# A change to a kernel

A Trainium2 kernel in Tile. Each change is traced through the code before it is run; then its result is given, and at the end why.

## The inputs

From the reference program:

~~~python
D_MODEL = 1024
BATCH = 1
SEQ = 1024
DEPTH = 1
CHUNK = 64
N_META = 16
ATTN_HEADS = 8
ATTN_HEAD_DIM = 64
ATTN_WIDTH = ATTN_HEADS * ATTN_HEAD_DIM
Q_BLOCK = 128
SSM_WIDTH = 512
SSM_GROUP = 16
SSM_GROUPS = SSM_WIDTH // SSM_GROUP
SSM_STATE = 64
D_FF = 2816
CONV_WIDTH = 3
RMS_EPS = 1e-6
SPLITS = (ATTN_WIDTH, 2 * ATTN_WIDTH, 3 * ATTN_WIDTH, 3 * ATTN_WIDTH + ATTN_HEADS,
          3 * ATTN_WIDTH + ATTN_HEADS + SSM_WIDTH)
IN_WIDTH = 3 * ATTN_WIDTH + ATTN_HEADS + SSM_WIDTH + 2 * D_MODEL
kernel_name = "hybrid_fox_s5_convffn_meta"
_drawn_inputs = setup_inputs
def setup_inputs(seed: int = 0) -> dict:
    key = jax.random.key(seed)
    ks = jax.random.split(key, 24)
    f32 = jnp.float32
    n = lambda k, shape, s: jax.random.normal(k, shape, f32) * s
    L = DEPTH
    log_dt = jax.random.uniform(ks[13], (L, SSM_GROUPS), f32, math.log(1e-3), math.log(1e-1))
    lam_im = jnp.broadcast_to(math.pi * jnp.arange(SSM_STATE, dtype=f32), (L, SSM_GROUPS, SSM_STATE))
    return {
        "x": jax.random.normal(ks[0], (BATCH, SEQ, D_MODEL), f32),
        "meta_tokens": n(ks[1], (N_META, D_MODEL), 1.0),
        "norm_mix_g": 1.0 + n(ks[2], (L, D_MODEL), 0.02),
        "w_in": n(ks[3], (L, D_MODEL, IN_WIDTH), D_MODEL ** -0.5),
        "b_forget": 2.0 + n(ks[4], (L, ATTN_HEADS), 0.5),
        "w_attn_out": n(ks[5], (L, ATTN_WIDTH, D_MODEL), ATTN_WIDTH ** -0.5),
        "ssm_lambda_re": -0.5 + n(ks[6], (L, SSM_GROUPS, SSM_STATE), 0.01),
        "ssm_lambda_im": lam_im + n(ks[7], (L, SSM_GROUPS, SSM_STATE), 0.01),
        "ssm_b_re": n(ks[8], (L, SSM_GROUPS, SSM_STATE, SSM_GROUP), (2 * SSM_GROUP) ** -0.5),
        "ssm_b_im": n(ks[9], (L, SSM_GROUPS, SSM_STATE, SSM_GROUP), (2 * SSM_GROUP) ** -0.5),
        "ssm_c_re": n(ks[10], (L, SSM_GROUPS, SSM_GROUP, SSM_STATE), SSM_STATE ** -0.5),
        "ssm_c_im": n(ks[11], (L, SSM_GROUPS, SSM_GROUP, SSM_STATE), SSM_STATE ** -0.5),
        "ssm_d": n(ks[12], (L, SSM_WIDTH), 1.0),
        "ssm_log_dt": log_dt,
        "w_glu": n(ks[14], (L, SSM_WIDTH, 2 * D_MODEL), SSM_WIDTH ** -0.5),
        "w_o": n(ks[15], (L, D_MODEL, D_MODEL), D_MODEL ** -0.5),
        "norm_ffn_g": 1.0 + n(ks[16], (L, D_MODEL), 0.02),
        "w_ffn_up": n(ks[17], (L, D_MODEL, 2 * D_FF), D_MODEL ** -0.5),
        "ffn_conv_w": n(ks[18], (L, CONV_WIDTH, 2 * D_FF), CONV_WIDTH ** -0.5),
        "ffn_conv_b": n(ks[19], (L, 2 * D_FF), 0.01),
        "w_ffn_down": n(ks[20], (L, D_FF, D_MODEL), D_FF ** -0.5),
        "norm_final_g": 1.0 + n(ks[21], (D_MODEL,), 0.02),
    }
def setup_inputs(seed=0):
    import zlib
    import numpy as np
    out = dict(_drawn_inputs(seed))
    spreads = {}
    factors = {'norm_mix_g': 6.29,
     'ssm_lambda_re': 8.0,
     'ssm_lambda_im': 2.953,
     'ssm_b_re': 4.144,
     'ssm_b_im': 4.179,
     'ssm_c_re': 4.199,
     'ssm_c_im': 4.172,
     'ssm_log_dt': 3.037,
     'norm_ffn_g': 4.012,
     'ffn_conv_b': 8.0,
     'norm_final_g': 2.747}
    for name, (base, spread) in spreads.items():
        noise = np.random.default_rng([zlib.crc32(name.encode()), seed]).standard_normal(out[name].shape)
        drawn = base * np.exp(spread * noise) if base else spread * noise
        out[name] = __import__('jax').numpy.asarray(drawn.astype(out[name].dtype))
    for name, factor in factors.items():
        out[name] = (out[name] * factor).astype(out[name].dtype)
    return out
~~~

## The kernel

This version passes the check below. Parts that the changes do not touch are left out, as marked.

~~~python
import math
from contextlib import ExitStack
import concourse.bass as bass
import concourse.tile as tile
from concourse import mybir
from concourse.masks import make_identity
from concourse._compat import with_exitstack
F = mybir.dt.float32
R = mybir.dt.float32r
I32 = mybir.dt.int32
BF = mybir.dt.bfloat16
AF = mybir.ActivationFunctionType
ALU = mybir.AluOpType
AX = mybir.AxisListType
PSUM = bass.MemoryType.PSUM
DRAM = bass.MemoryType.DRAM
P = 128
D = 1024
KD = D // P
META = 16
SEQ = 1024
L = META + SEQ
H = 8
DH = 64
AW = H * DH
SW = 512
G = 32
GC = 16
NS = 64
DFF = 2816
NFF = DFF // P
EPS = 1e-6
T0 = META - 2
LQ = L - T0
CH = 8
NCH = L // CH
GQ = G // 4
BLK = [(0, 272), (272, 384), (656, 384)]
QBLK = [(0, 342), (342, 342), (684, 342)]
TILES = [(0, META)] + [(META + P * i, P) for i in range(SEQ // P)]
@with_exitstack
def block_kernel(ctx, tc, x, meta, g1, w_q, w_k, w_v, w_f, w_u, w_g, b_f, w_ao, lam_d, bw_d, cw_d,
# ... lines 43 to 46 left out
    V, S, GP, PE, SY = nc.vector, nc.scalar, nc.gpsimd, nc.tensor, nc.sync
    def pool(stack, name, bufs=1, side=None, **k):
        return stack.enter_context(
            tc.tile_pool(name=name, bufs=bufs, side=side, reuse_waits="tile", **k))
# ... lines 51 to 56 left out
    def mm_ps():
        mm_n[0] += 1
        if mm_n[1] and mm_n[0] % 4 == 0:
            return po_ps()
        return pp.tile([P, 512], F, tag="mm", name="mm", bufs=3)
    def po_ps():
        return pp.tile([P, 512], F, tag="po", name="po", bufs=1)
    def s_ps(name="sp"):
        return pp.tile([P, 512], F, tag="sp", name=name, bufs=2)
    alt = [0]
    def st_ps():
        alt[0] ^= 1
        return s_ps() if alt[0] else t_ps()
    def t_ps(name="tp"):
        return pp.tile([P, 512], F, tag="tp", name=name, bufs=2)
    ident = cp.tile([P, P], F, name="ident")
    make_identity(nc, ident)
    nhalf = cp.tile([P, 1], F, name="nhalf")
    V.memset(nhalf, -0.5)
    one = cp.tile([P, 1], F, name="one")
    V.memset(one, 1.0)
    u_d = dp.tile([SW // P, P, P // GC, NCH], F, name="u_d")
    y_d = dp.tile([SW // P, P, P // GC, NCH], F, name="y_d")
    g_d = dp.tile([2 * D, LQ], F, name="g_d")
    m_d = dp.tile([D, LQ], F, name="m_d")
    f_d = dp.tile([H, L], F, name="f_d")
    l_d = dp.tile([H, L], F, name="l_d")
    o_d = dp.tile([AW, L], F, name="o_d")
    h_d = dp.tile([SEQ, D], F, name="h_d")
    a_d = dp.tile([DFF, SEQ], F, name="a_d")
    t_d = {p: dp.tile([DFF // 2, 512], F, name=f"t_d{p}") for p in (1, 2, 3, 5)}
    def stack(pl, t, n, s_=None):
        if s_ is None:
            s_ = pl.tile([P, KD, 64], R, tag="stk", name="stk")
        GP.memset(s_.bitcast(F), 0.0)
        for o, src in ((0, xhi), (32, xlo)):
            GP.tensor_copy(s_[:, :, o:o + n], src[:, :, t:t + n].bitcast(F))
        return s_
    def stacked(ps, s_, whi, wlo):
        for i in range(KD):
            PE.matmul(ps[:64], s_[:, i], whi[:, i], start=(i == 0), stop=False)
            PE.matmul(ps[:64], s_[:, i], wlo[:, i], start=False, stop=(i == KD - 1))
    def after(inst, first):
        tc.add_manual_dep(inst.ins, first.ins.name, mybir.DependencyInfo(
            mybir.DependencyClass.NoSync, mybir.DependencyReason.DATA), reason="order")
    def split_lo(eng, out_, src, hi):
        return eng.tensor_tensor(out_, src, hi.bitcast(F), ALU.subtract)
    def wchunk(src, k, eng=None, act=False, adds=False):
        raw = wp.tile([P, k, P], F, tag="raw", name="raw", padded_shape=[P, KD, P])
        (GP if act else SY).dma_start(raw, src)
        hi = wp.tile([P, k, P], R, tag="whi", name="whi", padded_shape=[P, KD, P])
        lo = wp.tile([P, k, P], R, tag="wlo", name="wlo", padded_shape=[P, KD, P])
# ... lines 109 to 118 left out
    def dense_steps(ps, whi, wlo, ahi, alo, k):
        for i in range(k):
            yield PE.matmul(ps, whi[:, i, :], ahi[:, i], start=(i == 0), stop=False)
            yield PE.matmul(ps, whi[:, i, :], alo[:, i], start=False, stop=False)
            yield PE.matmul(ps, wlo[:, i, :], ahi[:, i], start=False, stop=(i == k - 1))
    def dense(*a):
        run(dense_steps(*a))
    def run(gen):
        for _ in gen:
            pass
    def norm_rows(pl, src, n, gB, xs, sq=None):
        if sq is None:
            sq = pl.tile([P, D], BF, tag="sq", name="sq")
        ss = pl.tile([P, 1], F, tag="ss", name="ss", bufs=3)
        sq_ = S.activation(sq[:n], src, AF.Square, accum_out=ss[:n])
        va = pl.tile([P, 1], F, tag="vr", name="vr", bufs=3)
        V.tensor_scalar(va[:n], ss[:n], 1.0 / D, EPS, ALU.mult, ALU.add)
        rs = pl.tile([P, 1], F, tag="rs", name="rs", bufs=3)
        GP.tensor_tensor(rs[:n], va[:n], nhalf[:n], ALU.pow)
        scaled = V.scalar_tensor_tensor(out=xs[:n], in0=src, scalar=rs[:n], in1=gB[:n], op0=ALU.mult, op1=ALU.mult)
        return sq_, scaled
# ... lines 140 to 152 left out
    def m_ps():
        return pp.tile([P, 512], F, tag="mm", name="mm", bufs=3)
    def parts(B, pieces, shift):
        return [(n, p0, shift + p0, [[t_[:, :, p0:p0 + n] for t_ in b] for b in B]) for p0, n in pieces]
    def seven(pl, A, kh, pieces, top, bot, one_by_one=False):
# ... lines 158 to 161 left out
        for n, l_, r_, B in pieces:
            if isinstance(pl, list):
                c1, u2, u3 = (t_[:, :n] for t_ in pl[len(st)])
            else:
                c1, u2, u3 = (pl.tile([P, wide], F, tag=tag, name=tag, bufs=2)[:, :n] for tag in ("c1", "u2", "u3"))
            st.append(dict(n=n, c1=c1, u2=u2, u3=u3, l=slice(l_, l_ + n), r=slice(r_, r_ + n), B=B))
        def prod(q, key, bank, a, b):
            joins = bank is None
            if not joins:
                q[key] = bank()[:, :q["n"]]
            ps, b = q[key], q["B"][b]
            for i in range(kh):
                bh, bl = (t_[:, i] for t_ in b)
                PE.matmul(ps, a[0][:, i], bh, start=(i == 0 and not joins), stop=False, skip_group_check=True)
                PE.matmul(ps, a[0][:, i], bl, start=False, stop=False, skip_group_check=True)
                PE.matmul(ps, a[1][:, i], bh, start=False, stop=(i == kh - 1), skip_group_check=True)
            return ps
        def add(to, a, b):
            V.tensor_tensor(to, a, b, ALU.add)
# ... lines 181 to 189 left out
    def weight_forms(a11, a12, a21, a22, combine, split_q):
        A11 = split_q(a11)
        s3 = combine(a11, a21, ALU.subtract)
        s2 = combine(a22, s3, ALU.subtract)
        S2, A12, S3 = split_q(s2), split_q(a12), split_q(s3)
        s4 = combine(a12, s2, ALU.subtract)
        s1 = combine(a21, a22, ALU.add)
        S1, A22, S4 = split_q(s1), split_q(a22), split_q(s4)
        return [A11, S3, S2, S1, A12, A22, S4]
    turn = [0]
    def rot():
        turn[0] += 1
        return (t_ps, s_ps, t_ps, s_ps, po_ps)[turn[0] % 5]()
    xp = pool(ctx, "feat", side="left")
    xhi = xp.tile([P, KD, L], R, name="xhi")
    xlo = xp.tile([P, KD, L], R, name="xlo")
# ... lines 206 to 209 left out
    g1B = sp.tile([P, D], F, tag="pc1", name="g1B")
    uc = {}
    uraw = [wp.tile([P, KD, P], F, tag="raw", name="uraw") for _ in range(2)]
    uraw += [sp.tile([P, KD, P], F, tag="Tm", name="uraw", bufs=2) for _ in range(2)]
    for tag, shape, n in (("U", [P, D], 2), ("ta", [P, GQ // 2, NCH], 1), ("tb", [P, GQ // 2, NCH], 1),
                          ("sm", [P, G], 1), ("usb", [P, CH, NCH], 2), *((t_, [P, CH, NCH], 1) for t_ in
                          ("pc0", "psn0", "pc1", "psn1")), ("sy", [P, D], 3), ("Gm", [P, D], 2)):
        sp.tile(shape, F, tag=tag, name=tag, bufs=n)
    def u_weights(m):
        hi = wp.tile([P, KD, P], R, tag="whi", name="whi")
        lo = wp.tile([P, KD, P], R, tag="wlo", name="wlo")
        for j in range(2):
            sl = slice(4 * j, 4 * j + 4)
            S.copy(hi[:, sl], uraw[m][:, sl])
            split_lo(V, lo[:, sl], uraw[m][:, sl], hi[:, sl])
        uc[m] = hi, lo
    xm = sp.tile([META, D], F, tag="tq", name="xm", bufs=3)
# ... lines 227 to 229 left out
    xts = [sp.tile([P, D], F, tag=tag, name="xt", bufs=n) for tag, n in (("sy", 3), ("Gm", 2), ("Wi", 2), ("U", 2))
# ... lines 231 to 241 left out
    sq1 = sp.tile([P, D], BF, tag="psn1", name="sq")
# ... lines 243 to 260 left out
    def u_proj(m0):
        us = {}
        for m in (m0, m0 + 1):
            if m not in uc:
                u_weights(m)
            us[m] = sp.tile([P, CH, NCH], F, tag="usb", name="usb", bufs=2)
        order = [(b, m) for b in BLK for m in (m0, m0 + 1)]
# ... lines 268 to 276 left out
    def begin(q):
        ssm_tables(q)
        chains[q] = ssm_chain(q)
        next(chains[q])
# ... lines 281 to 290 left out
    okeep = {}
    def gate_chunk(i, pl, tanh):
        whi, wlo = wchunk(w_g[i], KD, GP, act=not tanh, adds=not tanh)
        if tanh:
            gs = pl.tile([P, LQ], F, tag="gs", name="gs", bufs=1)
        for t, n in QBLK:
# ... lines 297 to 301 left out
            else:
                gs = pl.tile([P, LQ // 3], F, tag="gs", name="gs", bufs=2)
# ... lines 304 to 317 left out
    fraw = fp.tile([P, KD, H], F, name="fraw")
    wf = fp.tile([P, KD, 64], R, name="wf")
    bf = fp.tile([H, 1], F, name="bf")
    def forget_w():
        SY.dma_start(fraw, w_f)
        SY.dma_start(bf, b_f.unsqueeze(1))
        GP.memset(wf.bitcast(F), 0.0)
        S.copy(wf[:, :, :H], fraw)
        split_lo(V, wf[:, :, 32:32 + H], fraw, wf[:, :, :H])
    st_k = ExitStack()
    qps = [pool(st_k, "qkA", side="left")]
    def qk_tiles(pr):
        return {n: qps[pr % 2].tile([P, L], R, tag=n, name=n) for n in ("q0", "q1", "k0", "k1", "kl")}
    def project_qk(pr, t_):
        for w in range(2):
            whi, wlo = wchunk((w_q, w_k)[w][pr], KD, GP if pr else V, act=pr == 0)
# ... lines 334 to 353 left out
    TH = L // 2
    NC2 = NCH // 2
    T3, T2, T1 = ([zp.tile([P, 2, TH], R, name=f"z{i}{w}") for w in "hl"] for i in (3, 2, 1))
    zhi = zp.tile([P, 4, L], R, name="zhi")
    zlo = zp.tile([P, 4, L], R, name="zlo")
    def zblock(r, h_):
        return [t_[:, 2 * r:2 * r + 2, TH * h_:TH * h_ + TH] for t_ in (zhi, zlo)]
    def forget():
        fl_ = gz.tile([P, L], F, tag="gl", name="fl_", bufs=2)[:H]
        fx = gz.tile([P, L], F, tag="gl", name="fx", bufs=2)[:H]
        for t, n in BLK:
            ps = mm_ps()
            for i in range(KD):
                PE.matmul(ps[:64, :n], wf[:, i, :], xhi[:, i, t:t + n], start=(i == 0), stop=False)
                PE.matmul(ps[:64, :n], wf[:, i, :], xlo[:, i, t:t + n], start=False, stop=(i == KD - 1))
            S.copy(fx[:, t:t + n], ps[32:32 + H, :n])
            V.scalar_tensor_tensor(out=fl_[:, t:t + n], in0=ps[:H, :n], scalar=bf, in1=fx[:, t:t + n],
                                   op0=ALU.add, op1=ALU.add)
        SY.dma_start(l_d, fl_)
    def forget_sums():
        fl_ = gz.tile([P, L], F, tag="ms", name="fl_", bufs=2)[:H]
        fx = gz.tile([P, L], F, tag="ms", name="fx", bufs=2)[:H]
        SY.dma_start(fl_, l_d)
        V.scalar_tensor_tensor(out=fx, in0=fl_, scalar=-1.0, in1=fl_, op0=ALU.mult, op1=ALU.max)
        S.activation(fx, fx, AF.Exp, scale=-1.0)
        S.activation(fx, fx, AF.Ln, bias=one[:H])
        V.scalar_tensor_tensor(out=fx, in0=fl_, scalar=0.0, in1=fx, op0=ALU.min, op1=ALU.subtract)
# ... lines 381 to 385 left out
    def fold(t_):
        return t_.rearrange("p (n j) -> p j n", j=CH)
    def load_z():
        zts = []
        for m in range(4):
            tag = "gl" if m % 2 else "ms"
            zt = gz.tile([P, CH, NCH], F, tag=tag, name="zt", bufs=2)
# ... lines 393 to 396 left out
        for m in range(4):
# ... lines 398 to 400 left out
            split_lo(V, zl, zts[m][:, :, :w_], zh)
        def part(r, h_, k):
            return zts[2 * r + k][:, :, NC2 * h_:NC2 * h_ + NC2]
        T4 = zblock(0, 1)
        for k in range(2):
            fa, fb = (gz.tile([P, L], F, tag="cg", name="zf", bufs=2) for _ in range(2))
# ... lines 407 to 417 left out
    def glu(i):
        gs = gz.tile([P, LQ], F, tag="gl", name="gl", bufs=2, padded_shape=[P, L])
        SY.dma_start(gs, g_d[D + P * i:D + P * i + P])
        raw = wp.tile([P, KD, P], F, tag="raw", name="raw")
        for q in range(2):
            SY.dma_start(raw[:, 4 * q:4 * q + 4], w_glu[KD * q + i])
        def split_q(src):
            t_ = slots[n_used[0] % len(slots)]
            n_used[0] += 1
            S.copy(t_[:, 0], src)
            split_lo(GP if i and n_used[0] % 7 in (5, 6) else V, t_[:, 1], src, t_[:, 0])
            return t_[:, 0], t_[:, 1]
        def combine(a, b, op):
            f_ = zp.tile([P, 2, P], F, tag="sf", name="sf", bufs=2)
            (GP if i else V).tensor_tensor(f_, a, b, op)
            return f_
        A = weight_forms(raw[:, 0:2], raw[:, 2:4], raw[:, 4:6], raw[:, 6:8], combine, split_q)
        ms = gz.tile([P, L], F, tag="ms", name="ms", bufs=2)
        cg = gz.tile([P, L], F, tag="cg", name="cg", bufs=2)
# ... lines 437 to 439 left out
    def gate(i, gs, ms, cg, behind=None):
        for q in range(3):
            sl = slice(342 * q, 342 * q + 342)
            sg = S.activation(cg[:, sl], cg[:, sl], AF.Sigmoid)
            if behind is not None:
                after(sg, behind)
            GP.tensor_tensor(cg[:, sl], cg[:, sl], gs[:, sl], ALU.mult)
            V.tensor_tensor(ms[:, sl], ms[:, sl], cg[:, sl], ALU.mult)
        SY.dma_start(m_d[P * i:P * i + P], ms)
# ... lines 449 to 451 left out
    qk = qk_tiles(0)
# ... lines 453 to 456 left out
    for q in range(4):
        t_ = wp.tile([P, 2, 2, 2, P], R, tag="wlo" if q % 2 else "whi", name="ops")
        slots += [t_[:, 0], t_[:, 1]]
    t_ = zp.tile([P, 2, 2, 2, P], R, name="ops")
# ... lines 461 to 467 left out
    vt = vp.tile([P, len(TILES), H, P], R, name="vt")
# ... lines 469 to 471 left out
    wvh = wvp.tile([P, KD, AW], R, name="wvh")
    wvl = wvp.tile([P, KD, AW], R, name="wvl")
    def value_weights(q):
        if q < 2:
            raw = wp.tile([P, 2, AW], F, tag="raw", name="raw")
        else:
            raw = gz.tile([P, L], F, tag="gl" if q == 2 else "cg", name="raw", bufs=2)
            raw = raw[:, :2 * AW].rearrange("p (k m) -> p k m", k=2)
        SY.dma_start(raw, w_v[:, 2 * q:2 * q + 2])
        sl = slice(2 * q, 2 * q + 2)
        cp_ = S.copy(wvh[:, sl], raw)
        split_lo(V, wvl[:, sl], raw, wvh[:, sl])
        return cp_
    def values():
        def lead(ps, t, n):
            for i in range(KD):
                PE.matmul(ps[:n], xhi[:, i, t:t + n], wvh[:, i], start=(i == 0), stop=False)
                PE.matmul(ps[:n], xlo[:, i, t:t + n], wvh[:, i], start=False, stop=False)
            return ps
        ahead = {c: lead(mm_ps(), *TILES[c]) for c in (1, 2)}
        for c, (t, n) in [*enumerate(TILES)][1:] + [(0, TILES[0])]:
            ps = ahead.get(c) or mm_ps()
            o = ps[:n]
            if c == 0:
                stacked(ps, vstk, wvh, wvl)
                mv = wvp.tile([META, AW], F, name="mv")
# ... lines 498 to 500 left out
            else:
                if c not in ahead:
                    lead(ps, t, n)
                for i in range(KD):
                    PE.matmul(o, xhi[:, i, t:t + n], wvl[:, i], start=False, stop=(i == KD - 1))
            p3 = o.rearrange("p (h d) -> p h d", d=DH)
            S.copy(vt[:n, c, :, :DH], p3)
            split_lo(V, vt[:n, c, :, DH:], p3, vt[:n, c, :, :DH])
    firsts = [value_weights(q) for q in range(4)]
    gate(*last_glu, behind=firsts[3])
    vstk = stack(wvp, 0, META)
    forget_sums()
    values()
# ... lines 514 to 517 left out
    st_a = ExitStack()
    qps.append(pool(st_k, "qkB", side="left"))
    ap = pool(st_a, "attn", side="left")
    KS = [META + P * c for c in range(len(TILES))]
    qzero = [[ap.tile([P, P], R, name=f"qz{e}{j}") for j in range(2)] for e in range(2)]
# ... lines 523 to 525 left out
    def scores(t_, e, c, fb):
        t, n = TILES[c]
        kc = KS[c]
        Qs, Ks = t_[f"q{e}"], t_[f"k{e}"]
        hr = slice(64 * e, 64 * e + 64)
        m_ = max(n, 32)
        dg = kc - n
        qz = qzero[e][c % 2]
        GP.tensor_copy(qz[hr, :m_], Qs[hr, t:t + m_].bitcast(F))
        fm = ap.tile([P, P], F, tag="fm", name="fm", bufs=2)
        GP.affine_select(out=fm[:n, :n], in_=fb[:n, dg:kc], pattern=[[-1, n]],
                         compare_op=ALU.is_ge, fill=-1e30, base=0, channel_multiplier=1)
        pt = ap.tile([P, L], F, tag="pt", name="pt", bufs=4)
        mx = ap.tile([P, 4], F, tag="mx", name="mx", bufs=4)
        nb = -(-kc // 512)
        w = -(-kc // nb // 8) * 8
        ns = 0
        for b in range(nb):
            a0, a1 = b * w, min(kc, b * w + w)
            ps = s_ps()
            PE.matmul(ps[:m_, :a1 - a0], Qs[:, t:t + m_], Ks[:, a0:a1], start=True, stop=False)
            PE.matmul(ps[:m_, :a1 - a0], qz[:, :m_], t_["kl"][:, a0:a1], start=False, stop=True)
            for lo, hi, src in ((a0, min(a1, dg), fb), (max(a0, dg), a1, None)):
                if hi <= lo:
                    continue
                s_ = fb[:n, lo:hi] if src is not None else fm[:n, lo - dg:hi - dg]
                V.tensor_tensor_reduce(out=pt[:n, lo:hi], in0=ps[:n, lo - a0:hi - a0], in1=s_, scale=1.0,
                                       scalar=-3e38, op0=ALU.add, op1=ALU.max, accum_out=mx[:n, ns:ns + 1])
                ns += 1
        nm = ap.tile([P, 4], F, tag="nm", name="nm", bufs=4)
        if ns > 1:
            V.reduce_max(nm[:n, 0:1], mx[:n, :ns], axis=AX.X)
        V.tensor_scalar(nm[:n, 1:2], nm[:n, 0:1] if ns > 1 else mx[:n, :1], -0.125, None, ALU.mult)
        S.activation(pt[:n, :kc], pt[:n, :kc], AF.Exp, bias=nm[:n, 1:2], scale=0.125, accum_out=nm[:n, 2:3])
        V.reciprocal(nm[:n, 3:4], nm[:n, 2:3])
        GP.tensor_scalar(pt[:n, :kc], pt[:n, :kc], nm[:n, 3:4], 1.0, ALU.mult, ALU.mult)
        return pt
    def pv(h, cs, pts, ob):
        e = h % 2
        t, n = TILES[cs[0]]
        w = n * len(cs)
        po = po_ps()
        groups = [(0,)] + [(j, j + 1) for j in range(1, cs[-1], 2)]
        def order(grp):
            return grp[::-1] if grp[-1] > cs[0] else grp
        def keys(grp):
            return P if cs[0] else TILES[grp[0]][1]
        def turn(grp):
            tp = t_ps()
            kn = keys(grp)
            z = 0
            for gi, kk in enumerate(order(grp)):
                for ci, p_ in enumerate(pts):
                    k0 = TILES[kk][0]
                    o = (gi * len(pts) + ci) * n
                    if kk > cs[ci]:
                        z = o + n
                        continue
                    PE.transpose(tp[:kn, o:o + n], p_[:n, k0:k0 + kn], ident[:n, :n])
            tw = len(grp) * w
            th = ap.tile([P, 512], R, tag="th", name="th", bufs=2)
            tl = ap.tile([P, 512], R, tag="tl", name="tl", bufs=2)
            if z:
                GP.memset(th[:kn, :z].bitcast(F), 0.0)
                GP.memset(tl[:kn, :z].bitcast(F), 0.0)
            S.copy(th[:kn, z:tw], tp[:kn, z:tw])
            split_lo(V, tl[:kn, z:tw], tp[:kn, z:tw], th[:kn, z:tw])
            return th, tl
        nxt = turn(groups[0])
        for g_, grp in enumerate(groups):
            th, tl = nxt
            kn = keys(grp)
            if g_ + 1 < len(groups):
                nxt = turn(groups[g_ + 1])
            if n == P:
                fill()
            for gi, kk in enumerate(order(grp)):
                last = kk == order(groups[-1])[-1]
                PE.matmul(po[:, :w], vt[:kn, kk, h, :], th[:kn, gi * w:gi * w + w], start=(kk == 0), stop=False)
                mk = PE.matmul(po[:, :w], vt[:kn, kk, h, :], tl[:kn, gi * w:gi * w + w], start=False, stop=last)
            marks.append(mk)
        ot = ap.tile([64, 256], F, tag="ot", name="ot", bufs=1)
        S.copy(ot[:, :w], po[64:, :w])
        V.tensor_tensor(ob[64 * e:64 * e + 64, :w], po[:64, :w], ot[:, :w], ALU.add)
    GA = [2, 1, 1, 3]
    SLACK = 5
    QKN = 2 * len(BLK) * 3 * KD
    GAN = len(QBLK) * 3 * KD
    HOOKS = 2 * sum(1 + (c + 1) // 2 for c in range(1, len(TILES), 2))
    stream = iter(())
    left = [0, 0]
    marks = []
    def fill():
        k = -(-left[0] // max(1, left[1]))
        left[1] -= 1
        anchor = marks[-SLACK] if len(marks) >= SLACK else None
        for _ in range(k):
            if left[0] > 0:
                left[0] -= 1
                mm = next(stream, None)
                if mm is not None and anchor is not None:
                    tc.add_manual_dep(mm.ins, anchor.ins.name, mybir.DependencyInfo(
                        mybir.DependencyClass.NoSync, mybir.DependencyReason.DATA), reason="spread")
                    anchor = None
    def chain_(*gens):
        for g_ in gens:
            yield from g_
    units = [((0,), e) for e in range(2)] + [((c, c + 1), e) for c in range(1, len(TILES), 2) for e in range(2)]
    mm_n[1] = False
    done = 0
    for pr in range(H // 2):
        fbs = []
        for e in range(2):
            fb = ap.tile([P, L], F, tag="fb", name="fb", bufs=2)
            SY.dma_start(fb, f_d[2 * pr + e].partition_broadcast(P))
            fbs.append(fb)
        gens, cnt = [], 0
        last_pair = pr == H // 2 - 1
        if not last_pair:
            qk_next = qk_tiles(pr + 1)
            gens.append(project_qk(pr + 1, qk_next))
            cnt += QKN
        for i in range(done, done + GA[pr]):
            gens.append(gate_chunk(i, ap, True))
            cnt += GAN
        done += GA[pr]
        stream = chain_(*gens)
        left[:] = [cnt, HOOKS]
        if pr == 0:
            for _ in range(24):
                next(stream)
                left[0] -= 1
        obs = {}
        def second(cs, e, pts):
            if e == 0:
                obs[cs] = ap.tile([P, 256], F, tag="ob", name="ob", bufs=1)
            pv(2 * pr + e, cs, pts, obs[cs])
            if e == 1:
                t, w = TILES[cs[0]][0], sum(TILES[c][1] for c in cs)
                if last_pair:
                    oh, ol = okeep[pr]
                    S.copy(oh[:, t:t + w], obs[cs][:, :w])
                    split_lo(V, ol[:, t:t + w], obs[cs][:, :w], oh[:, t:t + w])
                else:
                    SY.dma_start(o_d[P * pr:P * pr + P, t:t + w], obs[cs][:, :w])
        if last_pair:
            spare = qk_tiles(pr + 1)
            okeep[pr] = (spare["q0"], spare["q1"])
            okeep[0] = (spare["k0"], spare["k1"])
            of = spare["kl"].bitcast(F)
            SY.dma_start(of, o_d[:P])
            S.copy(spare["k0"], of)
            split_lo(GP, spare["k1"], of, spare["k0"])
        prev = None
        for cs, e in units:
            pts = [scores(qk, e, c, fbs[e]) for c in cs]
            if prev:
                second(*prev)
            prev = (cs, e, pts)
        second(*prev)
        run(stream)
        if pr < H // 2 - 1:
            qk = qk_next
    st_a.close()
    st_v.close()
    if "o_d" in dbg:
        SY.dma_start(dbg["o_d"], o_d)
    mm_n[1] = True
    st_o = ExitStack()
    wop = pool(st_o, "wo", side="right")
    def wo_half(pl, hf, rp, rtag):
        hi = pl.tile([P, KD, 512], R, name=f"woh{hf}")
        lo = pl.tile([P, KD, 512], R, name=f"wol{hf}")
        for m in range(4):
            raw = rp.tile([P, KD, P], F, tag=rtag, name="raw", bufs=1 if rtag == "wraw" else 2)
            SY.dma_start(raw, w_o[4 * hf + m])
            sl = slice(P * m, P * m + P)
            S.copy(hi[:, :, sl], raw)
            split_lo(V, lo[:, :, sl], raw, hi[:, :, sl])
        return hi, lo
    st_m = ExitStack()
    mg = pool(st_m, "mergein", side="left")
    for m in (1, 2):
        of = mg.tile([P, LQ], F, tag="mi", name="of", bufs=2)
        S.dma_start(of, o_d[P * m:P * m + P, T0:])
        okeep[m] = mg.tile([P, LQ], R, name=f"ohi{m}"), mg.tile([P, LQ], R, name=f"olo{m}")
        S.copy(okeep[m][0], of)
        split_lo(V, okeep[m][1], of, okeep[m][0])
    def side_loads(i):
        ga = None
        if i < KD - 1:
            ga = mg.tile([P, LQ], F, tag="ga", name="ga", bufs=2)
            SY.dma_start(ga, g_d[P * i:P * i + P])
        mi = mg.tile([P, LQ], F, tag="mi", name="mi", bufs=2)
        SY.dma_start(mi, m_d[P * i:P * i + P])
        return ga, mi
    side = side_loads(0)
    for mm in gate_chunk(KD - 1, mg, True):
        tc.add_manual_dep(mm.ins, marks[-1].ins.name, mybir.DependencyInfo(
            mybir.DependencyClass.NoSync, mybir.DependencyReason.DATA), reason="reserve")
    os_ = [(m, *(o[:, -LQ:] for o in okeep[m])) for m in (0, 3, 1, 2)]
    for i in range(KD):
        ga, mi = side if i == 0 else side_loads(i)
        ga = ga if i < KD - 1 else okeep["g"]
        whi, wlo = wchunk(w_ao[i], 4)
        for t, n in QBLK:
            ps = mm_ps()
            for m, oh, ol in os_:
                PE.matmul(ps[:, :n], whi[:, m, :], oh[:, t:t + n], start=(m == 0), stop=False)
                PE.matmul(ps[:, :n], whi[:, m, :], ol[:, t:t + n], start=False, stop=False)
                PE.matmul(ps[:, :n], wlo[:, m, :], oh[:, t:t + n], start=False, stop=(m == 2))
            V.tensor_tensor(ga[:, t:t + n], ps[:, :n], ga[:, t:t + n], ALU.mult)
        V.tensor_tensor(mi, mi, ga, ALU.add)
        S.copy(xhi[:, i, T0:], mi)
        split_lo(GP, xlo[:, i, T0:], mi, xhi[:, i, T0:])
        if i == 1:
            wo = [wo_half(wop, 0, mg, "wraw")]
# ... lines 743 to 746 left out
    QP = 256
    KH = KD // 2
    st_t = ExitStack()
    tl = pool(st_t, "tleft", side="left")
    SLOT = KH * (QP + 2)
    def slot(tag, n, name, dt=F):
        return tl.tile([P, n], dt, tag=tag, name=name, padded_shape=[P, SLOT])
# ... lines 754 to 761 left out
    g2B = n2.tile([P, D], F, name="g2B")
# ... lines 763 to 766 left out
    def wo_tile(hf, c, t, n):
# ... lines 768 to 771 left out
        if c == 0:
            stacked(ps, hstk, woh, wol)
            ml = n2.tile([2, 512], F, tag="xs", name="ml", bufs=2, padded_shape=[2, D])
# ... lines 775 to 790 left out
    cwt = fc.tile([P, 4, 2 * NFF], F, name="cwt")
    SY.dma_start(cwt, cwt_d)
    def cwc(j, m):
        return cwt[:, j, m:m + 1]
    rp = pool(st_r, "upw", side="right")
    for q in range(3):
        rp.tile([P, KD, P], F, tag="raw", name="raw", bufs=3)
    for q in range(8):
        rp.tile([P, 2, KH, P], R, tag="sw", name="sw", bufs=8)
    st_f = ExitStack()
    fp = pool(st_f, "upf", side="right")
    for q in range(2):
        fp.tile([P, KH, P], F, tag="sf", name="sf", bufs=2)
    t1 = pool(st_f, "tright", side="right")
    PW = [QP, QP + 2]
    PL = [(0, QP), (2 * QP, 3 * QP)]
    HOME = {(0, 1): "a1", (0, 2): "a2", (0, 3): "hm", (0, 4): "stk", (1, 3): "h0", (1, 4): "h1", (1, 1): "h2", (1, 2): "h3"}
    raws = {}
    def place(tag, p, name, dt):
        pl = t1 if tag in ("a1", "a2") else tl
        t_ = pl.tile([P, KH * PW[p]], dt, tag=tag, name=name, padded_shape=[P, SLOT])
        return t_.rearrange("p (k n) -> p k n", k=KH)
    def form(p, q):
        if (p, q) not in raws:
            raws[p, q] = place(HOME[p, q], p, f"t{q}f", F)
        return raws[p, q]
    def keep(hf, t3, col, n):
        a = col - T0
        for p in range(2):
            for h_ in range(2):
                q0 = PL[p][h_]
                lo_, hi_ = max(a, q0), min(a + n, q0 + PW[p])
                if lo_ < hi_:
                    S.copy(form(p, (1 if h_ else 3) + hf)[:, :, lo_ - q0:hi_ - q0], t3[:, :, lo_ - a:hi_ - a])
    copied = []
    for c, (t, n) in N2:
        dst = wo_tile(1, c, t, n)
        xs = n2.tile([P, D], F, tag="xs", name="xs", bufs=2)
# ... lines 829 to 838 left out
    for q in range(3):
        ha.tile([P, LQ], F, tag="h", name="hg", bufs=3, padded_shape=[P, LQ + 2])
    def up_raw(m):
        raw = rp.tile([P, KD, P], F, tag="raw", name="raw", bufs=3)
        SY.dma_start(raw, w_up[m])
        return raw
    def ring():
        t_ = rp.tile([P, 2, KH, P], R, tag="sw", name="sw", bufs=8)
        return t_[:, 0], t_[:, 1]
    def split_q(src):
        hi, lo = ring()
        S.copy(hi, src)
        split_lo(V, lo, src, hi)
        return hi, lo
    sums = []
    def combine(a, b, op):
        f_ = fp.tile([P, KH, P], F, tag="sf", name="sf", bufs=2)
        sums.append(GP.tensor_tensor(f_, a, b, op))
        return f_
    def w_block(k, h_, j):
        c0 = P * (2 * j + k)
        return w_dn[c0:c0 + P, 512 * h_:512 * h_ + 512]
    def down_weight_sums(i, first):
        def own(p, j):
            return t_d[p][P * j:P * j + P]
        for back, p, src, more in ((0, 3, lambda j: w_block(0, 0, j), False), (0, 1, lambda j: w_block(0, 1, j), False),
                                   (1, 3, lambda j: w_block(0, 1, j), True), (1, 1, lambda j: w_block(1, 1, j), True),
                                   (2, 2, lambda j: own(3, j), False), (3, 2, lambda j: w_block(1, 1, j), True),
                                   (4, 5, lambda j: own(2, j), False), (5, 5, lambda j: w_block(1, 0, j), True)):
            j = i - back
            if 0 <= j < NFF // 2:
                d_ = GP.dma_start(own(p, j), src(j), accum_op=ALU.add) if more else SY.dma_start(own(p, j), src(j))
                after(d_, first)
    def glue(g_, v_, c):
        S.activation(g_, g_, AF.Silu)
        (V if c == NFF - 1 else GP).tensor_tensor(v_, v_, g_, ALU.mult)
        (GP if c >= NFF - 2 else SY).dma_start(a_d[P * c:P * c + P], v_)
    convs = []
    def conv_out(m, tag):
        return slot("h4" if tag == "og" else "h5", SEQ, tag)
    def plain_pair(c):
        res = []
        last = c == NFF - 1
        banks = iter((m_ps, m_ps, m_ps, s_ps, t_ps, s_ps) if last else (m_ps, m_ps, m_ps, po_ps, m_ps, m_ps))
        for m, tag in ((NFF + c, "og"), (c, "ov")):
            raw = up_raw(m)
            w2 = [split_q(raw[:, KH * q:KH * q + KH]) for q in range(2)]
            if last:
                o = down1.tile([P, SEQ], F, tag=tag, name=tag, padded_shape=[P, LQ + 2])
# ... lines 888 to 907 left out
    LOW = {2: ("hm", "stk"), 3: ("a1", "a2"), 1: ("h6", "h7"), 4: ("h3", "h2")}
    def token_forms(p):
        b, d, a, c = (form(p, q) for q in (1, 2, 3, 4))
        T3, T1, T2, T4 = d, b, a, c
        def op(o, u, v, how):
            for k in range(0, KH, 2):
                V.tensor_tensor(*(t_[:, k:k + 2] for t_ in (o, u, v)), how)
# ... lines 915 to 919 left out
        for i, t_ in ((2, T2), (3, T3), (1, T1), (4, T4)):
            if p == 0:
                hi, lo = (tq.tile([P, KH, QP], R, name=f"t{i}{w}") for w in "hl")
# ... lines 923 to 936 left out
        def x_(r, h_):
            c0 = T0 + PL[p][h_]
            return [t_[:, KH * r:KH * r + KH, c0:c0 + PW[p]] for t_ in (xhi, xlo)]
        return PW[p], *PL[p], [x_(0, 0), done[3], done[2], done[1], x_(1, 0), done[4], x_(1, 1)]
    def block_pair(c):
        rg, rv = up_raw(NFF + c), up_raw(c)
        n_ = len(sums)
        A = weight_forms(rg[:, :KH], rg[:, KH:], rv[:, :KH], rv[:, KH:], combine, split_q)
        down_weight_sums(c - 2, sums[n_])
        hg = ha.tile([P, LQ], F, tag="h", name="hg", bufs=3, padded_shape=[P, LQ + 2])
        hv = ha.tile([P, LQ], F, tag="h", name="hv", bufs=3, padded_shape=[P, LQ + 2])
# ... lines 948 to 969 left out
    def op_tiles(a, b):
        return [down1.tile([P, 4, 512], R, name=f"op{q}") for q in range(a, b)]
    def a_room(kh):
        for q in range(3):
            down1.tile([P, 512], F, tag=f"a{kh}{q}", name="ar")
# ... lines 975 to 977 left out
    for tag in ("og", "ov"):
        down1.tile([P, D], F, tag=tag, name=tag, padded_shape=[P, LQ + 2])
    for q in range(8):
        down1.tile([P, 512], F, tag="w", name="wr", bufs=8)
# ... lines 982 to 985 left out
    def flat(t_):
        return t_.rearrange("p k n -> p (k n)")
# ... lines 988 to 991 left out
    def raw_tile(j, k, h_):
        if (k, h_) not in pairs.setdefault(j, {}):
            if j % 4 < 3:
                t_ = down1.tile([P, 512], F, tag=f"a{k}{h_}{j % 4}", name="ar")
            else:
                if k == 0:
                    halves[j, h_] = (dn.tile([P, D], F, tag="a3", name="a3") if h_ else
                                     down1.tile([P, D], F, tag="og", name="a3", padded_shape=[P, LQ + 2]))
# ... lines 1000 to 1006 left out
    USES = {0: ((0, 0),), 4: ((1, 0),), 1: ((0, 0), (0, 1)), 2: ((1, 1), (0, 0)), 5: ((1, 1),), 3: ((1, 1), (0, 1)),
            6: ((0, 0), (1, 0))}
    def forms(g, p):
# ... lines 1010 to 1015 left out
        for j in groups[g]:
            wr.append(down1.tile([P, 512], F, tag="w", name="wr", bufs=8))
            SY.dma_start(wr[-1], w_block(*own_w[p], j) if p in own_w else t_d[p][P * j:P * j + P])
        sub, add = ALU.subtract, ALU.add
# ... lines 1020 to 1047 left out
    JOINS = {4: 0, 5: 1, 6: 3}
    MINUS = (1, 2, 3, 6)
    SETS = ((m_ps, m_ps, m_ps, po_ps), (s_ps, t_ps, s_ps, t_ps))
    held = {}
    def banks(g, p):
        if p in JOINS:
            return held[JOINS[p]]
        held[p] = [b() for b in SETS[(g + (p == 1)) % 2]]
        if (g, p) == items[-2]:
            spare.append(s_ps())
        return held[p]
    spare = []
    HALF = [slice(0, 512), slice(512, D)]
    ss = {}
    def square(c, cols):
        s_ = dn.tile([P, 1], F, tag="ss", name="ss", bufs=4)
        S.activation(sq[:, :cols.stop - cols.start], hs[c][:, cols], AF.Square, accum_out=s_)
        va = dn.tile([P, 1], F, tag="va", name="va", bufs=12)
        ss[c], more = va, ss.get(c, eps)
        return S.activation(va, s_, AF.Identity, bias=more, scale=1.0 / D)
    def finish(c, a, b):
        rs = dn.tile([P, 1], F, tag="rs", name="rs", bufs=2)
        GP.tensor_tensor(rs, ss[c], nhalf, ALU.pow)
        right = V.scalar_tensor_tensor(out=hs[c][:, b], in0=hs[c][:, b], scalar=rs, in1=gfB[:, b], op0=ALU.mult, op1=ALU.mult)
        SY.dma_start(out[P * c:P * c + P, b], hs[c][:, b])
        left = S.activation(hs[c][:, a], hs[c][:, a], AF.Copy, scale=rs)
        S.dma_start(out[P * c:P * c + P, a], hs[c][:, a])
        scaled.append((right, left))
    scaled = []
    def product(g, p, slots, first, last, cuts):
        l_, r_ = HALF
        joins = p in JOINS
# ... lines 1080 to 1122 left out
    ORDER = (0, 4, 1, 2, 5, 3, 6)
    groups = [range(0, 3), range(3, 7), range(7, 11)]
# ... lines 1125 to 1127 left out
    def prepare():
        new = []
        while len(ready) < len(items) and room[0] >= len(groups[items[len(ready)][0]]):
            g, p = items[len(ready)]
            room[0] -= len(groups[g])
            ready[g, p], mine = forms(g, p)
            new += mine
        return new
# ... lines 1136 to 1139 left out
    sq = dn.tile([P, 512], BF, name="sq")
    eps = dn.tile([P, 1], F, name="eps")
    V.memset(eps, EPS)
    for tag, b_ in (("ss", 4), ("va", 12), ("rs", 2)):
        for q in range(b_):
            dn.tile([P, 1], F, tag=tag, name=tag, bufs=b_)
    gfB = down1.tile([P, D], F, tag="ov", name="gfB", padded_shape=[P, LQ + 2])
    dn.tile([P, D], F, tag="a3", name="a3")
    hs = {c: dn.tile([P, D], F, name=f"hs{c}") for c in range(KD)}
    u2 = [dn.tile([P, 512], F, name=f"u2{c}") for c in range(4)]
# ... lines 1150 to 1158 left out
def ssm(tc, after, sp, s_ps, ident, u_d, y_d, lam_d, bw_d, cw_d, d_sk, l_dt):
    nc = tc.nc
    V, S, GP, PE, SY = nc.vector, nc.scalar, nc.gpsimd, nc.tensor, nc.sync
    n_small = [0]
    log = []
    def TS(*a):
        log.append(V.tensor_scalar(*a))
    def TT(*a):
        log.append(V.tensor_tensor(*a))
    bufs = dict(Gm=2, Tm=2, Wi=2, U=2, tq=3, sy=3, wr=2, wi=2, dt8=1, ta=1, tb=1, pc0=1, psn0=1, pc1=1, psn1=1, dg=1)
    def big(tag, shape, name=None):
        return sp.tile(shape, F, tag=tag, name=name or tag, bufs=bufs[tag])
    def sm(shape, name=None, dt=F):
        n_small[0] += 1
        nm = name or f"sm{n_small[0]}"
        return sp.tile(shape, dt, name=nm, tag=nm)
# ... lines 1175 to 1181 left out
    def loads():
        SY.dma_start(cAB, cw_d)
        SY.dma_start(bw, bw_d)
        SY.dma_start(dT, d_sk)
    def rest():
# ... lines 1187 to 1193 left out
        W = [P, G]
        def rnd(o, a):
            TS(o, a, 12582912.0, 12582912.0, ALU.add, ALU.subtract)
        def STT(o, a, c, b, op0, op1):
            log.append(V.scalar_tensor_tensor(out=o, in0=a, scalar=c, in1=b, op0=op0, op1=op1))
        def horner(o, z, cs):
            TS(o, z, cs[0], None, ALU.mult)
            for c in cs[1:]:
                STT(o, o, c, z, ALU.add, ALU.mult)
        def expf(o, a):
            n, r, t, e = tmp
            TS(n, a, 1.4426950408889634, None, ALU.mult)
            TS(n, n, -126.0, 127.0, ALU.max, ALU.min)
            rnd(n, n)
            STT(r, n, -0.693359375, a, ALU.mult, ALU.add)
            STT(r, n, 2.12194440e-4, r, ALU.mult, ALU.add)
            horner(t, r, [1 / 5040, 1 / 720, 1 / 120, 1 / 24, 1 / 6, 0.5, 1.0])
            TS(e, n, 127.0, 8388608.0, ALU.add, ALU.mult)
            STT(o, t, 1.0, e.bitcast(F), ALU.add, ALU.mult)
        def absf(o, a):
            V.scalar_tensor_tensor(out=o, in0=a, scalar=-1.0, in1=a, op0=ALU.mult, op1=ALU.max)
        def cmul(o, a, br, bi, t, u):
            TT(t, a, br, ALU.mult)
            TT(u, a, bi, ALU.mult)
            TT(o[:, 0], t[:, 0], u[:, 1], ALU.subtract)
            TT(o[:, 1], t[:, 1], u[:, 0], ALU.add)
# ... lines 1220 to 1222 left out
        a, th = sm(W), sm(W)
# ... lines 1224 to 1230 left out
        V.scalar_tensor_tensor(out=r, in0=k, scalar=-1.5703125, in1=th, op0=ALU.mult, op1=ALU.add)
        V.scalar_tensor_tensor(out=r, in0=k, scalar=-4.837512969970703125e-4, in1=r, op0=ALU.mult, op1=ALU.add)
        V.scalar_tensor_tensor(out=r, in0=k, scalar=-7.54978995489188216e-8, in1=r, op0=ALU.mult, op1=ALU.add)
# ... lines 1234 to 1236 left out
        cs, sn = ec[:, 0], ec[:, 1]
# ... lines 1238 to 1244 left out
        V.scalar_tensor_tensor(out=m, in0=t1, scalar=-4.0, in1=k, op0=ALU.mult, op1=ALU.add)
# ... lines 1246 to 1252 left out
        E = big("wr", [P, 2, CH, G], "E")
        w1, w2 = (big(n, [P, 2, 4, G], n) for n in ("ta", "tb"))
        def both(t_, n):
            return t_.unsqueeze(1).broadcast_to([P, 2, n, G])
# ... lines 1257 to 1263 left out
        pr, pi = sm([P, CH + 1, G]), sm([P, CH + 1, G])
# ... lines 1265 to 1289 left out
        NP_ = G // 2
        NLG = NCH.bit_length()
# ... lines 1292 to 1303 left out
        NH = NP_ // 2
# ... lines 1305 to 1334 left out
        SH = [P, G, GC]
        def bc(t_):
            return t_.unsqueeze(2).broadcast_to(SH)
# ... lines 1338 to 1343 left out
        HQ = GQ // 2
# ... lines 1345 to 1352 left out
            def bcx(t_, n):
                return t_[:, g0:g0 + GQ].unsqueeze(2).broadcast_to([P, GQ, n, GC])
            def bcp(t_, n):
                return t_[:, :n, g0:g0 + GQ].rearrange("p t g -> p g t").unsqueeze(3).broadcast_to([P, GQ, n, GC])
# ... lines 1357 to 1389 left out
        def chain(qt):
            g0 = qt * GQ
            Gm, Tm, Wi, dt8 = state.pop(qt)
            U = big("U", [P, GQ, NCH])
# ... lines 1394 to 1413 left out
            def fl(t_):
                return t_.rearrange("p a n -> p (a n)")
# ... lines 1416 to 1431 left out
            Y = big("sy", [P, GQ, NCH], "Y")
# ... lines 1433 to 1445 left out
_OUTS = [((1, SEQ, D), "float32")]
# ... lines 1447 to 1450 left out
    def by_rows(w):
        return w.reshape(-1, P, w.shape[1]).transpose(1, 0, 2)
    def blocks(w):
        return w.reshape(w.shape[0] // P, P, -1, P).transpose(2, 1, 0, 3)
    def twice(re, im):
        return _np.stack([_np.concatenate([re, im]), _np.concatenate([im, re])], axis=1)
# ... lines 1457 to 1468 left out
def kernel(**inputs):
# ... lines 1470 to 1476 left out
    for name, a in _laid_out(**inputs).items():
        a = _np.ascontiguousarray(a)
        arrays[f"in_{name}_dram"] = a
        args.append(nc.dram_tensor(f"in_{name}_dram", a.shape, _mybir.dt.from_np(a.dtype), kind="ExternalInput").ap())
    for i, (shape, dtype) in enumerate(_OUTS):
        dt = _mybir.dt.from_np(_np.dtype(dtype))
        args.append(nc.dram_tensor(f"out_{i}_dram", shape, dt, kind="ExternalOutput").ap())
# ... lines 1484 to 1488 left out
~~~

## The check

Each version is built for the chip and then run in the instruction-level simulator with its race detector on. The run must end, and the outputs must be finite and agree with the reference within bounds. A version can fail by a data race, a semaphore race, a deadlock, NaN or inf, wrong values, a read of memory that it has not written, or a refusal by the build. The simulator fills memory that was never written with NaN and refuses most reads of bytes that still belong to an earlier tile. Tile gives a tile its slot at its first write; tiles of one tag take their slots in the order in which the code first writes them, while other ready work may be reordered; a deadlock over slots is found when the kernel is built.

## Change 1, to the kernel above

~~~diff
--- before.py
+++ after.py
@@ -535,8 +535,12 @@
         fm = ap.tile([P, P], F, tag="fm", name="fm", bufs=2)
         GP.affine_select(out=fm[:n, :n], in_=fb[:n, dg:kc], pattern=[[-1, n]],
                          compare_op=ALU.is_ge, fill=-1e30, base=0, channel_multiplier=1)
-        pt = ap.tile([P, L], F, tag="pt", name="pt", bufs=4)
-        mx = ap.tile([P, 4], F, tag="mx", name="mx", bufs=4)
+        if c:
+            pt = ap.tile([P, L], F, tag="pt", name="pt", bufs=4)
+        else:
+            pt = ap.tile([P, P], F, tag="p0", name="p0", bufs=2)
+            GP.memset(pt, 0.0)
+        mx = ap.tile([P, 4], F, tag="mx", name="mx", bufs=3)
         nb = -(-kc // 512)
         w = -(-kc // nb // 8) * 8
         ns = 0
@@ -560,58 +564,64 @@
         V.reciprocal(nm[:n, 3:4], nm[:n, 2:3])
         GP.tensor_scalar(pt[:n, :kc], pt[:n, :kc], nm[:n, 3:4], 1.0, ALU.mult, ALU.mult)
         return pt
-    def pv(h, cs, pts, ob):
+    def pv(h, cs, pts, ob, first):
         e = h % 2
-        t, n = TILES[cs[0]]
+        n = TILES[cs[0]][1]
         w = n * len(cs)
+        extra = META - T0 if first is not None else 0
         po = po_ps()
         groups = [(0,)] + [(j, j + 1) for j in range(1, cs[-1], 2)]
         def order(grp):
             return grp[::-1] if grp[-1] > cs[0] else grp
-        def keys(grp):
-            return P if cs[0] else TILES[grp[0]][1]
+        def width(grp):
+            return w + extra * (grp == (0,))
         def turn(grp):
             tp = t_ps()
-            kn = keys(grp)
             z = 0
+            if width(grp) > w:
+                PE.transpose(tp[:, :P], first, ident)
+                tp = tp[:, T0:]
             for gi, kk in enumerate(order(grp)):
                 for ci, p_ in enumerate(pts):
                     k0 = TILES[kk][0]
-                    o = (gi * len(pts) + ci) * n
+                    o = (gi * len(pts) + ci) * n + width(grp) - w
                     if kk > cs[ci]:
                         z = o + n
                         continue
-                    PE.transpose(tp[:kn, o:o + n], p_[:n, k0:k0 + kn], ident[:n, :n])
+                    PE.transpose(tp[:, o:o + n], p_[:n, k0:k0 + P], ident[:n, :n])
             tw = len(grp) * w
+            if width(grp) > w:
+                tw += extra
             th = ap.tile([P, 512], R, tag="th", name="th", bufs=2)
             tl = ap.tile([P, 512], R, tag="tl", name="tl", bufs=2)
             if z:
-                GP.memset(th[:kn, :z].bitcast(F), 0.0)
-                GP.memset(tl[:kn, :z].bitcast(F), 0.0)
-            S.copy(th[:kn, z:tw], tp[:kn, z:tw])
-            split_lo(V, tl[:kn, z:tw], tp[:kn, z:tw], th[:kn, z:tw])
+                GP.memset(th[:, :z].bitcast(F), 0.0)
+                GP.memset(tl[:, :z].bitcast(F), 0.0)
+            S.copy(th[:, z:tw], tp[:, z:tw])
+            split_lo(V, tl[:, z:tw], tp[:, z:tw], th[:, z:tw])
             return th, tl
         nxt = turn(groups[0])
         for g_, grp in enumerate(groups):
             th, tl = nxt
-            kn = keys(grp)
             if g_ + 1 < len(groups):
                 nxt = turn(groups[g_ + 1])
-            if n == P:
-                fill()
-            for gi, kk in enumerate(order(grp)):
-                last = kk == order(groups[-1])[-1]
-                PE.matmul(po[:, :w], vt[:kn, kk, h, :], th[:kn, gi * w:gi * w + w], start=(kk == 0), stop=False)
-                mk = PE.matmul(po[:, :w], vt[:kn, kk, h, :], tl[:kn, gi * w:gi * w + w], start=False, stop=last)
+            fill()
+            for part in (th, tl):
+                for gi, kk in enumerate(order(grp)):
+                    o = slice(gi * w, gi * w + width(grp))
+                    mk = PE.matmul(po[:, w + extra - width(grp):w + extra], vt[:, kk, h, :], part[:, o], start=(kk == 0 and part is th),
+                                   stop=(part is tl and kk == order(groups[-1])[-1]))
             marks.append(mk)
-        ot = ap.tile([64, 256], F, tag="ot", name="ot", bufs=1)
-        S.copy(ot[:, :w], po[64:, :w])
-        V.tensor_tensor(ob[64 * e:64 * e + 64, :w], po[:64, :w], ot[:, :w], ALU.add)
+        w += extra
+        oh = ob[64 * e:64 * e + 64, :w]
+        S.copy(oh, po[64:, :w])
+        V.tensor_tensor(oh, po[:64, :w], oh, ALU.add)
     GA = [2, 1, 1, 3]
     SLACK = 5
     QKN = 2 * len(BLK) * 3 * KD
     GAN = len(QBLK) * 3 * KD
     HOOKS = 2 * sum(1 + (c + 1) // 2 for c in range(1, len(TILES), 2))
+    LAST_UNIT = 1 + (len(TILES) - 1) // 2
     stream = iter(())
     left = [0, 0]
     marks = []
@@ -630,9 +640,27 @@
     def chain_(*gens):
         for g_ in gens:
             yield from g_
-    units = [((0,), e) for e in range(2)] + [((c, c + 1), e) for c in range(1, len(TILES), 2) for e in range(2)]
+    units = [((c, c + 1), e) for c in range(1, len(TILES), 2) for e in range(2)]
     mm_n[1] = False
     done = 0
+    obs = {}
+    prev = None
+    def second(pr, cs, e, pts, first):
+        last_pair = pr == H // 2 - 1
+        if e == 0:
+            obs[cs] = ap.tile([P, 256 + META - T0], F, tag="ob", name="ob", bufs=1)
+        pv(2 * pr + e, cs, pts, obs[cs], first)
+        if e == 1:
+            t, w = TILES[cs[0]][0], sum(TILES[c][1] for c in cs)
+            if first is not None:
+                t, w = T0, w + META - T0
+            ob = obs[cs][:, :w]
+            if last_pair:
+                oh, ol = okeep[pr]
+                S.copy(oh[:, t:t + w], ob)
+                split_lo(V, ol[:, t:t + w], ob, oh[:, t:t + w])
+            else:
+                SY.dma_start(o_d[P * pr:P * pr + P, t:t + w], ob)
     for pr in range(H // 2):
         fbs = []
         for e in range(2):
@@ -650,24 +678,11 @@
             cnt += GAN
         done += GA[pr]
         stream = chain_(*gens)
-        left[:] = [cnt, HOOKS]
+        left[:] = [cnt, HOOKS - LAST_UNIT * (pr == 0) + LAST_UNIT * last_pair]
         if pr == 0:
             for _ in range(24):
                 next(stream)
                 left[0] -= 1
-        obs = {}
-        def second(cs, e, pts):
-            if e == 0:
-                obs[cs] = ap.tile([P, 256], F, tag="ob", name="ob", bufs=1)
-            pv(2 * pr + e, cs, pts, obs[cs])
-            if e == 1:
-                t, w = TILES[cs[0]][0], sum(TILES[c][1] for c in cs)
-                if last_pair:
-                    oh, ol = okeep[pr]
-                    S.copy(oh[:, t:t + w], obs[cs][:, :w])
-                    split_lo(V, ol[:, t:t + w], obs[cs][:, :w], oh[:, t:t + w])
-                else:
-                    SY.dma_start(o_d[P * pr:P * pr + P, t:t + w], obs[cs][:, :w])
         if last_pair:
             spare = qk_tiles(pr + 1)
             okeep[pr] = (spare["q0"], spare["q1"])
@@ -676,13 +691,14 @@
             SY.dma_start(of, o_d[:P])
             S.copy(spare["k0"], of)
             split_lo(GP, spare["k1"], of, spare["k0"])
-        prev = None
         for cs, e in units:
             pts = [scores(qk, e, c, fbs[e]) for c in cs]
+            first = scores(qk, e, 0, fbs[e]) if cs == units[0][0] else None
             if prev:
                 second(*prev)
-            prev = (cs, e, pts)
-        second(*prev)
+            prev = (pr, cs, e, pts, first)
+        if last_pair:
+            second(*prev)
         run(stream)
         if pr < H // 2 - 1:
             qk = qk_next
~~~

### Trace

1. The hunks in order.
 - `scores`: tile 0 gets `pt` from tag `p0` ([P,P], bufs=2) and is zeroed by `GP.memset`; `mx` goes from 4 bufs to 3.
 - `pv`: takes `first`. All 128 key rows are always used, and two extra query columns go into group (0,). Hi and lo parts run as separate passes, and `fill()` is unconditional. Tag `ot` is gone; the halves are summed in `ob`.
 - `LAST_UNIT` is new, and `units` loses `((0,), e)`.
 - `second` moves out of the pair loop. `ob` is [P,258], and the store starts at column T0.
 - `left` is recounted, and `prev` is carried from one pair to the next.

2. Space: `p0` adds 2 x 512 = 1024 bytes per partition, and removing `ot` gives back 1024. `ob` grows from 1024 to 1032, and `mx` gives back one 16-byte buffer. The unrounded sum falls by 8 bytes; rounded to 32 bytes it is level. No refusal for space follows.

3. Tile 0 scores: t=0, n=16, kc=16, m_=32, dg=0, nb=1, w=16. `GP.memset(pt, 0.0)` covers all 128x128, then `tensor_tensor_reduce` fills `pt[:16, 0:16]`. Exp and scaling stay inside that block. Is any byte of `first` unwritten when `PE.transpose(tp[:, :P], first, ident)` reads all of it? The memset closes that, and Tile orders it against the later writes.

4. `turn` for cs=(1,2), grp (0,): w=256, extra=16-14=2, width=258. The first transpose writes bank columns 0..127, with queries 0..15 in columns 0..15. After `tp = tp[:, T0:]`, ci=0 has o=2, which is bank columns 16..143; ci=1 has o=130, bank columns 144..271. The overlap 16..127 is rewritten by a later transpose on the same engine, and the PSUM page of the Trainium skill says PSUM writes land in issue order. These are fresh transposes, not continuations of a sum. tw=258 fits both the 498 columns left and `th`'s 512.

5. Group (1,2): `order` gives (2,1). kk=2 exceeds cs[0]=1, so z=128. The transposes land at 128, 256 and 384, and tw=512. The memset of `th[:, :128]` and `tl[:, :128]` completes both tiles. For the last unit (7,8), kk=8 reads `p_[:n, 912:1040]`, and kc=1040 was written. Nothing is left over.

6. Key rows: can rows 16..127 of `vt[:, 0, h, :]` be unwritten? The old `keys` already returned P whenever cs[0] was nonzero, so group (0,) of every such unit read `vt[:128, 0]`. The initialising lines 469-471 are left out. The added tile 0 columns carry exact zeros on those key rows. The set of `vt` bytes read is unchanged.

7. `po`: group (0,) writes columns 0:258 with start on the `th` pass; later groups write 2:258 without start. For the other units extra=0 and every group writes 0:256. The only start is on the first matmul of the bank, so no open sum loses its bits. 258 fp32 stay within 512. The stop falls on the `tl` pass at the last kk (1 for the first unit, 7 for the last).

8. The halves: `S.copy(oh, po[64:, :w])`, then `V.tensor_tensor(oh, po[:64, :w], oh, ALU.add)`. For e=1, one input is PSUM at partition 0 and the other SBUF at partition 64. The Vector page's hang condition needs two SBUF tensor inputs, and the PSUM page's limit is one PSUM tensor input; the first is not met and the second is not exceeded. The output equals its own input at the same addresses with the same pattern, so it is elementwise in place. Tile puts a wait between the copy and the add.

9. Slots across the carry: in pair 1 the first two `pt` tiles are made while the two from pair 0's last unit are still unread. That is 2+2=4, equal to bufs=4. `p0`: e=0 and e=1 are live together, bufs=2. `mx` dies inside its own `scores`. `fb` is not read by `second`. `ob` with bufs=1 is drained by the DMA or the copies at e=1 before the next e=0 writes it. No cycle over slots appears.

10. Counts: HOOKS = 2(2+3+4+5) = 28, LAST_UNIT = 5. Pair 0 runs 23 fills, pairs 1 and 2 run 28, and pair 3 runs 33. These match `left`. `second` takes `pr` from the tuple, so pair 2's last unit still goes to `o_d`, not to `okeep`. The manual edges go to earlier `marks`. Bodies of `project_qk` and `gate_chunk` are partly left out; the fill calls only move their issue point.

11. The store: for cs=(1,2), t=14 and w=258, so `o_d[P*pr:P*pr+P, 14:272]`. The next unit starts at 272 and the last ends at 1040. Who now writes columns 0..13? The old units `((0,), e)` wrote 0:16 of `o_d`; the new list has no such unit. No printed line writes those 14 columns.

12. Are they read? The merge loads for m=1,2 take `o_d[P*m:P*m+P, T0:]`, which skips them. The last pair does not: `of = spare["kl"].bitcast(F)` is [P, 1040], and `SY.dma_start(of, o_d[:P])` loads every column of rows 0..127, 0..13 included. `S.copy(spare["k0"], of)` and `split_lo(GP, spare["k1"], of, spare["k0"])` then read all 1040 columns.

13. Could the junk be harmless? `os_` takes `o[:, -LQ:]`, columns 14 on, so the output matmuls never use it. `okeep[3]` also has columns 0..13 unwritten, and nothing printed reads them. That protects the output, not the load: 128 x 14 elements of a DRAM tile are read though never written, and the simulator has NaN there. ScalarE and GpSimd then consume them. Pair 0's other columns are all stored before pair 3, so order is not at fault.

14. Weighing: arithmetic, slots and counts all hold. The one certain fault, on every schedule, is the whole-row load of `o_d[:P]` in the last pair, whose first 14 columns lost their writer. The forecast is a refused read of never-written memory; the same fault could be reported as NaN on the way.

Verdict before the run: it reads memory that it has not written, or goes out of bounds (chance of passing: 7 in 100).

### Result

The version produced NaN or inf.

~~~text
NonfiniteError: o_d_81 has 1792 nan elements, 1.3461538461538463%
~~~

## Trying a fix

Steps 11 and 12 found this fault. The 1792 NaN elements of `o_d_81` are 128 rows by the 14 columns below `T0`, and 1.346% is 1792 of the 133120 elements (128 by 1040) in the view `o_d[:P]` that the last pair loads.

~~~diff
--- before.py
+++ after.py
@@ -689,7 +689,7 @@
             okeep[0] = (spare["k0"], spare["k1"])
             of = spare["kl"].bitcast(F)
-            SY.dma_start(of, o_d[:P])
-            S.copy(spare["k0"], of)
-            split_lo(GP, spare["k1"], of, spare["k0"])
+            SY.dma_start(of[:, T0:], o_d[:P, T0:])
+            S.copy(spare["k0"][:, T0:], of[:, T0:])
+            split_lo(GP, spare["k1"][:, T0:], of[:, T0:], spare["k0"][:, T0:])
         for cs, e in units:
             pts = [scores(qk, e, c, fbs[e]) for c in cs]
~~~

The load, the copy and the split now touch only columns 14 to 1039, which pair 0 stored in full, and `o[:, -LQ:]` reads exactly those 1026 columns. No tile, slot or count changes. The optional `dbg` dump read unstored rows of the last pair before the change too, so it stays. What could remain is a value fault or a race that the early stop hid; the carried unit and the two extra query columns recount correctly. Chance of passing: 90 in 100.

The patched version passed the check.

The run confirms that the check passes once the load, the copy and the split start at `T0`; the patched version was not run on a chip. This cures the fault: the unwritten columns are no longer read, no order is added, and the change is kept whole. The optional `dbg` dump of `o_d` still reads rows 384 to 511 without their having been written, and now also columns 0 to 13 of the other rows.

## Why change 1 failed

The check's description lists both NaN and a read of memory that the version has not written as failures, and makes no exception for values that are not used later. Before the change the old unit `((0,), e)` stored columns 0:16 of `o_d`, which together with the stores of the other units covered the whole-row load.

On a chip the stale columns would do no harm: `os_` takes `o[:, -LQ:]`, columns 14 on, and the copies are elementwise. The code settles this; not run.

The trace in hindsight. The forecast named the right fault. Its first choice was a refused read; step 14's alternative, NaN on the way, is what the run reported. Steps 11 and 12 decided it, by setting the store from column 14 against the whole-row load.

Recounted and holding: step 10's 28, 23 and 33 fills, step 11's columns 14:272, and step 4's bank columns 16 to 143 and 144 to 271.

Step 6 does not need the left-out initialising lines of `vt`: the version before the change read the same bytes of it and passed. Step 10 rests in part on partly omitted bodies. The patched version keeps everything but the three repaired lines and passes, which settles the doubts about slots, counts and `vt` as far as the check goes.

To carry over. When a change narrows or moves the stores to a buffer, compare the columns still written with every later load of that buffer, including whole-row loads whose extra columns are sliced away afterwards.
